# A change to a kernel

A Trainium2 kernel in Tile. Each change is traced through the code before it is run; then its result is given, and at the end why.

## The inputs

From the reference program:

~~~python
D_MODEL = 1024
BATCH = 1
SEQ = 256
DEPTH = 1
ATTN_HEADS = 8
HEAD_DIM = D_MODEL // 16
ATTN_WIDTH = ATTN_HEADS * HEAD_DIM
ROPE_DIM = HEAD_DIM // 4
ROPE_THETA = 500000.0
MOBA_BLOCK = 256
MOBA_TOP_K = 3
QUERY_CHUNK = 64
POOL_WINDOWS = (2, 4, 8, 16)
POOL_GROUPS = len(POOL_WINDOWS)
POOL_WIDTH = D_MODEL // 2
POOL_GROUP_DIM = POOL_WIDTH // POOL_GROUPS
N_BRANCHES = 2
IN_WIDTH = 3 * ATTN_WIDTH + POOL_WIDTH + N_BRANCHES * D_MODEL
D_FF = 2816
CONV_WIDTH = 3
EPS = 1e-6
NEG_INF = -1e30
kernel_name = "hybrid_moba_pool_convffn"
_drawn_inputs = setup_inputs
def setup_inputs(seed: int = 0) -> dict:
    key = jax.random.key(seed)
    ks = jax.random.split(key, 17)
    L = DEPTH
    f32 = jnp.float32
    def nrm(k, shape, scale):
        return jax.random.normal(k, shape, f32) * scale
    return {
        "x": nrm(ks[0], (BATCH, SEQ, D_MODEL), 1.0),
        "norm_mix_g": 1.0 + nrm(ks[1], (L, D_MODEL), 0.02),
        "w_in": nrm(ks[2], (L, D_MODEL, IN_WIDTH), D_MODEL ** -0.5),
        "b_gate": nrm(ks[3], (L, N_BRANCHES * D_MODEL), 0.1),
        "q_norm_g": 1.0 + nrm(ks[4], (L, HEAD_DIM), 0.02),
        "k_norm_g": 1.0 + nrm(ks[5], (L, HEAD_DIM), 0.02),
        "w_pool": nrm(ks[6], (L, POOL_GROUPS, POOL_GROUP_DIM, POOL_GROUP_DIM), POOL_GROUP_DIM ** -0.5),
        "pool_scale": 1.0 + nrm(ks[7], (L, POOL_WIDTH), 0.1),
        "w_branch_attn": nrm(ks[8], (L, ATTN_WIDTH, D_MODEL), ATTN_WIDTH ** -0.5),
        "w_branch_pool": nrm(ks[9], (L, POOL_WIDTH, D_MODEL), POOL_WIDTH ** -0.5),
        "w_out": nrm(ks[10], (L, D_MODEL, D_MODEL), D_MODEL ** -0.5),
        "norm_ffn_g": 1.0 + nrm(ks[11], (L, D_MODEL), 0.02),
        "w_up": nrm(ks[12], (L, D_MODEL, 2 * D_FF), D_MODEL ** -0.5),
        "conv_w": nrm(ks[13], (L, CONV_WIDTH, 2 * D_FF), CONV_WIDTH ** -0.5),
        "conv_b": nrm(ks[14], (L, 2 * D_FF), 0.02),
        "w_down": nrm(ks[15], (L, D_FF, D_MODEL), D_FF ** -0.5),
    }
def setup_inputs(seed=0):
    import zlib
    import numpy as np
    out = dict(_drawn_inputs(seed))
    spreads = {}
    factors = {'norm_mix_g': 4.839,
     'b_gate': 3.091,
     'q_norm_g': 8.0,
     'k_norm_g': 8.0,
     'norm_ffn_g': 4.003,
     'conv_b': 4.211}
    for name, (base, spread) in spreads.items():
        noise = np.random.default_rng([zlib.crc32(name.encode()), seed]).standard_normal(out[name].shape)
        drawn = base * np.exp(spread * noise) if base else spread * noise
        out[name] = __import__('jax').numpy.asarray(drawn.astype(out[name].dtype))
    for name, factor in factors.items():
        out[name] = (out[name] * factor).astype(out[name].dtype)
    return out
~~~

## The kernel

This version passes the check below.

~~~python
from contextlib import ExitStack
import concourse.bass as bass
import concourse.tile as tile
from concourse import mybir
from concourse.masks import make_identity
from concourse._compat import with_exitstack
F32 = mybir.dt.float32
F32R = mybir.dt.float32r
AF = mybir.ActivationFunctionType
ALU = mybir.AluOpType
AX = mybir.AxisListType
P = 128
S = 256
NT = S // P
D = 1024
KD = D // P
H = 8
DH = 64
AW = H * DH
KA = AW // P
PW = 512
NG = 4
WINDOWS = (2, 4, 8, 16)
FF = 2816
KF = FF // P
ROPE = 16
HALF = ROPE // 2
EPS = 1e-6
NEG = -1e30
CH = 2048
C_FFN = 0
C_BG = C_FFN + KD
C_PS = C_BG + 2 * KD
C_CW = C_PS + NG
C_CB = C_CW + 3 * 2 * KF
C_QG = C_CB + 2 * KF
C_KG = C_QG + DH
C_COS = C_KG + DH
C_SIN = C_COS + NT * ROPE
C_END = C_SIN + NT * ROPE
LAG = 3
WARM = 8
RAWBUFS = 4
WBUFS = 4
STAGGER = 1
AHEAD = 4
FFN_AHEAD = 6
XCUTS = (1, 2, 4, 6, 8)
@with_exitstack
def hybrid_layer_kernel(ctx: ExitStack, tc: tile.TileContext, xq_d, par_d, wkv_d, wpg_d,
                        wpool_d, wba_d, wbp_d, wout_d, wup_d, wdn_d, out_d):
    nc = tc.nc
    const = ctx.enter_context(tc.tile_pool(name="const", bufs=1))
    raw_p = ctx.enter_context(tc.tile_pool(name="raw", bufs=RAWBUFS))
    whi_p = ctx.enter_context(tc.tile_pool(name="whi", bufs=WBUFS))
    wlo_p = ctx.enter_context(tc.tile_pool(name="wlo", bufs=WBUFS))
    act = ctx.enter_context(tc.tile_pool(name="act", bufs=1))
    mm = ctx.enter_context(tc.tile_pool(name="mm", bufs=4, space=bass.MemoryType.PSUM))
    mixer = ExitStack()
    pairs = ExitStack()
    ps2 = pairs.enter_context(tc.tile_pool(name="ps2", bufs=2, space=bass.MemoryType.PSUM))
    tmp = mixer.enter_context(tc.tile_pool(name="tmp", bufs=2))
    def bank(name):
        return mm.tile([P, 512], F32, tag="mm", name=name)
    def high(hi, src, scale=1.0):
        nc.scalar.activation(hi, src, AF.Copy, scale=scale)
    def low(lo, hi, src, scale=None):
        if scale is None:
            nc.vector.tensor_tensor(lo, src, hi.bitcast(F32), ALU.subtract)
        else:
            nc.vector.scalar_tensor_tensor(lo, src, scale, hi.bitcast(F32), ALU.mult, ALU.subtract)
    def mm3(out, st, mv, start, stop, **kw):
        (sh, sl), (mh, ml) = st, mv
        nc.tensor.matmul(out, sh, mh, start=start, stop=False, **kw)
        nc.tensor.matmul(out, sh, ml, start=False, stop=False, **kw)
        nc.tensor.matmul(out, sl, mh, start=False, stop=stop, **kw)
    order = [("q", None)] * 2 + [("k", wkv_d[c]) for c in range(2)]
    order += [("v", wkv_d[2 + c]) for c in range(2)] + [("p", wpg_d[c]) for c in range(2)]
    order += [("g", wpg_d[2 + c]) for c in range(5)] + [("pool", wpool_d)]
    order += [("g", wpg_d[2 + c]) for c in range(5, KD)]
    order += [("bp", wbp_d[c]) for c in range(2)] + [("ba", wba_d[c]) for c in range(2)]
    order += [("o", wout_d[c]) for c in range(4)]
    for i in range(KF):
        order.append(("up", wup_d[i]))
        if i >= LAG and (i - LAG) % 2 == 0:
            order.append(("dn", wdn_d[(i - LAG) // 2]))
    order += [("dn", wdn_d[c]) for c in range((KF - LAG + 1) // 2, KF // 2)]
    raws, his, los = {}, {}, {}
    loaded = [2]
    def load(parts=1):
        c = loaded[0]
        if c == len(order):
            return
        loaded[0] += 1
        name, src = order[c]
        n = src.shape[-1]
        raws[c] = raw_p.tile([P, CH], F32, tag="raw", name=f"raw_{name}{c}")
        for i in range(parts):
            sl = slice(i * n // parts, (i + 1) * n // parts)
            nc.sync.dma_start(out=raws[c][:, sl], in_=src[:, sl])
    def raw(c, sl):
        return xq[:, 4 * c + sl.start // 512, S:] if order[c][0] == "q" else raws[c][:, sl]
    pieces = []
    for c, (name, src) in enumerate(order):
        n = CH if name == "q" else src.shape[-1]
        parts = 4 if name == "q" else 2 if n == CH else 1
        pieces += [(c, slice(i * n // parts, (i + 1) * n // parts), i == 0, i == parts - 1) for i in range(parts)]
    at = [0, 0]
    spent = set()
    def oldest():
        return next((c for c in range(len(order)) if c not in spent), len(order))
    def next_high():
        if at[0] < len(pieces):
            c, sl, first, _ = pieces[at[0]]
            if c - oldest() >= WBUFS:
                return
            at[0] += 1
            if first:
                his[c] = whi_p.tile([P, CH], F32R, tag="whi", name=f"hi_{order[c][0]}{c}")
                los[c] = wlo_p.tile([P, CH], F32R, tag="wlo", name=f"lo_{order[c][0]}{c}")
            high(his[c][:, sl], raw(c, sl))
    def next_low(eager=False):
        if at[1] < at[0] - STAGGER or at[0] == len(pieces) > at[1] or (at[1] < at[0] and eager):
            c, sl, _, last = pieces[at[1]]
            at[1] += 1
            low(los[c][:, sl], his[c][:, sl], raw(c, sl))
            if last and order[c][0] != "q":
                load()
    used = [0]
    def ahead(upto=0):
        next_high()
        next_low()
        if at[1] - sum(p[0] < used[0] for p in pieces) < upto:
            next_high()
            next_low()
    def chunk(name):
        c = used[0]
        used[0] += 1
        spent.update(i for i in range(c) if order[i][0] != "dn")
        assert order[c][0] == name and all(p[0] > c for p in pieces[at[1]:]), (name, order[c][0])
        return his[c], los[c]
    ones = const.tile([P, P], F32, name="ones")
    nc.vector.memset(ones, 1.0)
    xq_all = act.tile([P, KD + KD * (S + AW)], F32, name="xq")
    gmix = xq_all[:, 0:KD]
    xq = xq_all[:, KD:].rearrange("p (k c) -> p k c", c=S + AW)
    xT = xq[:, :, 0:S]
    xhi = act.tile([P, KD, S], F32R, tag="xhi", name="xhi")
    xlo = act.tile([P, KD, S], F32R, tag="xlo", name="xlo")
    par = const.tile([P, C_END], F32, name="par")
    scrap = const.tile([P, 1], F32, name="scrap")
    nc.scalar.activation(scrap, ones[:, 0:1], AF.Copy)
    cut = 0
    for k in XCUTS:
        end = KD + k * (S + AW)
        nc.sync.dma_start(out=xq_all[:, cut:end], in_=xq_d[:, cut:end])
        cut = end
    load(2)
    nc.sync.dma_start(out=par, in_=par_d)
    for _ in range(RAWBUFS - 1):
        load()
    warm = bank("ps_warm")
    for i in range(WARM):
        nc.tensor.matmul(warm[:, 0:P], ones, ones, start=True, stop=True)
    ident = const.tile([P, P], F32, name="ident")
    make_identity(nc, ident)
    mhalf = const.tile([P, H], F32, name="mhalf")
    nc.gpsimd.memset(mhalf, -0.5)
    mask = const.tile([P, 3, P], F32, name="mask")
    nc.gpsimd.memset(mask, 0.0)
    nc.gpsimd.affine_select(out=mask[:, 1:3, :], in_=mask[:, 1:3, :], compare_op=ALU.is_ge, fill=NEG,
                            base=0, pattern=[[0, 2], [-1, P]], channel_multiplier=1)
    rcnt = const.tile([P, 16], F32, name="rcnt")
    nc.gpsimd.iota(rcnt, pattern=[[1, 16]], base=1, channel_multiplier=0,
                   allow_small_or_imprecise_dtypes=True)
    nc.vector.reciprocal(rcnt, rcnt)
    for k in range(KD):
        if k == 0:
            nc.vector.tensor_scalar(xhi[:, k, :], xT[:, k, :], gmix[:, k:k + 1], None, op0=ALU.mult)
        else:
            high(xhi[:, k, :], xT[:, k, :], gmix[:, k:k + 1])
        low(xlo[:, k, :], xhi[:, k, :], xT[:, k, :], gmix[:, k:k + 1])
        next_high()
        next_low(eager=True)
    R1 = const.tile([P, S], F32, name="R1")
    rtok1 = const.tile([P, NT], F32, name="rtok1")
    R2 = const.tile([P, S], F32, name="R2")
    rtok2 = const.tile([P, NT], F32, name="rtok2")
    diag = const.tile([P, NT, P], F32, name="diag")
    def token_rms(pr, ss, rtok, name):
        for t in range(NT):
            nc.tensor.matmul(pr[:, t:t + 1], ss[:, t * P:(t + 1) * P], ones[:, 0:1], start=True, stop=True)
        v = const.tile([P, NT], F32, name=f"var_{name}")
        nc.vector.tensor_scalar(v, pr[:, 0:NT], 1.0 / D, EPS, op0=ALU.mult, op1=ALU.add)
        nc.gpsimd.tensor_tensor(rtok, v, mhalf[:, 0:NT], ALU.pow)
    def diagonal(rtok):
        for t in range(NT):
            nc.vector.tensor_scalar(diag[:, t, :], ident, rtok[:, t:t + 1], None, op0=ALU.mult)
    def spread_rms(pb, R):
        nc.tensor.matmul(pb, ones, diag.rearrange("p t c -> p (t c)"), start=True, stop=True)
        nc.vector.tensor_copy(R, pb)
    qkT = act.tile([P, 2, KA, S], F32, tag="qk", name="qkT")
    qT, kT = qkT[:, 0], qkT[:, 1]
    vn = act.tile([P, 2 * NT, AW], F32, tag="v", name="vn")
    x2 = vn.rearrange("p a b -> p (a b)")
    def squares(i):
        n = KD // 2
        nc.scalar.activation(x2[:, i * n * S:(i + 1) * n * S].rearrange("p (k s) -> p k s", s=S),
                             xT[:, i * n:(i + 1) * n, :], AF.Square)
    def sum_squares():
        n = KD // 2
        while n:
            nc.vector.tensor_tensor(x2[:, 0:n * S], x2[:, 0:n * S], x2[:, n * S:2 * n * S], ALU.add)
            n //= 2
    def project(name, hook):
        pt = [bank(f"ps_{name}{t}") for t in range(NT)]
        for k in range(KD):
            if k % 4 == 0:
                hi, lo = chunk(name)
            sl = slice((k % 4) * 512, (k % 4 + 1) * 512)
            for sx, wx in ((xhi, hi), (xlo, hi), (xhi, lo)):
                for t in range(NT):
                    nc.tensor.matmul(pt[t], sx[:, k, t * P:(t + 1) * P], wx[:, sl], start=k == 0 and sx is xhi and wx is hi,
                                     stop=k == KD - 1 and wx is lo)
            hook(k)
        return pt
    def norm_evacuate(pt, t, gcol, name):
        r = rtok1[:, t:t + 1]
        g = par[:, None, gcol:gcol + DH].to_broadcast([P, H, DH])
        p3 = pt.rearrange("p (h d) -> p h d", d=DH)
        qg = tmp.tile([P, 2, 3 * P], F32, tag="big", bufs=4, name=f"qg_{name}{t}")
        qg = qg.rearrange("p a b -> p (a b)")[:, 0:AW].rearrange("p (h d) -> p h d", d=DH)
        q2 = tmp.tile([P, H, DH], F32, tag="q2", bufs=1, name=f"q2_{name}{t}")
        nc.scalar.activation(q2, p3, AF.Square, scale=r)
        nc.vector.scalar_tensor_tensor(qg, p3, r, g, ALU.mult, ALU.mult)
        ss = tmp.tile([P, H], F32, tag="ss", name=f"ss_{name}{t}")
        nc.vector.tensor_reduce(ss, q2, axis=AX.X, op=ALU.add)
        nc.vector.tensor_scalar(ss, ss, 1.0 / DH, EPS, op0=ALU.mult, op1=ALU.add)
        rh = tmp.tile([P, H], F32, tag="rh", name=f"rh_{name}{t}")
        nc.gpsimd.tensor_tensor(rh, ss, mhalf[:, 0:H], ALU.pow)
        nc.gpsimd.tensor_tensor(qg, qg, rh[:, :, None].to_broadcast([P, H, DH]), ALU.mult)
        cos = par[:, None, C_COS + t * ROPE:C_COS + (t + 1) * ROPE].to_broadcast([P, H, ROPE])
        sin = par[:, None, C_SIN + t * ROPE:C_SIN + (t + 1) * ROPE]
        ta = tmp.tile([P, H, ROPE], F32, tag="ropea", name=f"ra_{name}{t}")
        tb = tmp.tile([P, H, ROPE], F32, tag="ropeb", name=f"rb_{name}{t}")
        nc.gpsimd.tensor_tensor(ta, qg[:, :, 0:ROPE], cos, ALU.mult)
        nc.gpsimd.tensor_tensor(tb[:, :, 0:HALF], qg[:, :, HALF:ROPE],
                                sin[:, :, 0:HALF].to_broadcast([P, H, HALF]), ALU.mult)
        nc.gpsimd.tensor_tensor(tb[:, :, HALF:ROPE], qg[:, :, 0:HALF],
                                sin[:, :, HALF:ROPE].to_broadcast([P, H, HALF]), ALU.mult)
        nc.gpsimd.tensor_tensor(qg[:, :, 0:ROPE], ta, tb, ALU.add)
        return qg
    def to_heads(qg, t, dst, name):
        pq = bank(f"ps_t{name}{t}")
        flat = qg.rearrange("p h d -> p (h d)")
        for j in range(KA):
            nc.tensor.transpose(pq[:, j * P:(j + 1) * P], flat[:, j * P:(j + 1) * P], ident)
        nc.scalar.activation(dst[:, :, t * P:(t + 1) * P], pq.rearrange("p (j c) -> p j c", c=P), AF.Copy)
    def on_q(k):
        if k % 2 == 1:
            next_high()
            if k > 1:
                next_low()
            if k in (3, 5):
                squares(k // 2 - 1)
            if k == 5:
                sum_squares()
    def on_k(k):
        if k % 2 == 1:
            ahead()
        if k == 3:
            stat.append(ps2.tile([P, 2, 512], F32, tag="ps2", name="ps_n1"))
            token_rms(stat[0][:, 0, :], x2, rtok1, "n1")
            diagonal(rtok1)
            qg.append(norm_evacuate(ptq[0], 0, C_QG, "q"))
        if k == 5:
            qg.append(norm_evacuate(ptq[1], 1, C_QG, "q"))
        if k == 6:
            spread_rms(stat[0][:, 1, 0:S], R1)
    def on_v(k):
        if k % 2 == 1:
            ahead()
        if k == 1:
            kg.append(norm_evacuate(ptk[0], 0, C_KG, "k"))
        if k == 3:
            kg.append(norm_evacuate(ptk[1], 1, C_KG, "k"))
    qg, kg, stat = [], [], []
    ptq = project("q", on_q)
    ptk = project("k", on_k)
    ptv = project("v", on_v)
    for t in range(NT):
        nc.scalar.activation(vn[:, t, :], ptv[t], AF.Copy, scale=rtok1[:, t:t + 1])
    for t in range(NT):
        to_heads(qg[t], t, qT, "q")
    due = {}
    clock = [0]
    def later(n, fn, *args):
        due.setdefault(clock[0] + n, []).append((fn, args))
    def tick():
        clock[0] += 1
        for fn, args in due.pop(clock[0], []):
            fn(*args)
    def feature_tile(w, c, name):
        hi, lo = w
        ps = bank(f"ps_{name}")
        for k in range(KD):
            sl = slice(k * 256 + c * P, k * 256 + (c + 1) * P)
            mm3(ps[:, 0:S], (hi[:, sl], lo[:, sl]), (xhi[:, k, :], xlo[:, k, :]), k == 0, k == KD - 1)
        return ps
    poolh = act.tile([P, NG, S], F32R, tag="poolh", name="poolh")
    pooll = act.tile([P, NG, S], F32R, tag="pooll", name="pooll")
    PAD = 16
    def pool_group(g, ps):
        w = WINDOWS[g]
        u = tmp.tile([P, PAD + S], F32, tag="pu", name=f"pu{g}")
        nc.gpsimd.memset(u[:, 0:PAD], 0.0)
        nc.vector.tensor_tensor(u[:, PAD:], ps[:, 0:S], R1, ALU.mult)
        cur, step = u, 1
        while step < w:
            nxt = tmp.tile([P, PAD + S], F32, tag=f"pw{step % 3}", bufs=2, name=f"pw{g}_{step}")
            nc.gpsimd.tensor_copy(nxt[:, 0:step], cur[:, 0:step])
            nc.gpsimd.tensor_tensor(nxt[:, step:], cur[:, step:], cur[:, 0:PAD + S - step], ALU.add)
            cur, step = nxt, 2 * step
        later(2, pool_mean, g, u, cur)
    def pool_mean(g, u, cur):
        w = WINDOWS[g]
        pl = tmp.tile([P, S], F32, tag="pl", name=f"pl{g}")
        nc.vector.scalar_tensor_tensor(pl, cur[:, PAD:], 1.0 / w, u[:, PAD:], ALU.mult, ALU.subtract)
        fix = tmp.tile([P, 16], F32, tag="fix", name=f"fix{g}")
        nc.vector.tensor_tensor(fix[:, 0:w - 1], cur[:, PAD:PAD + w - 1], rcnt[:, 0:w - 1], ALU.mult)
        nc.vector.tensor_tensor(pl[:, 0:w - 1], fix[:, 0:w - 1], u[:, PAD:PAD + w - 1], ALU.subtract)
        high(poolh[:, g, :], pl)
        later(1, low, pooll[:, g, :], poolh[:, g, :], pl)
    for b in range(2):
        w = chunk("p")
        for c in range(2):
            ps = feature_tile(w, c, f"u{b}{c}")
            tick()
            ahead()
            pool_group(2 * b + c, ps)
    for t in range(NT):
        to_heads(kg[t], t, kT, "k")
    ath = act.tile([P, KA, S], F32R, tag="ath", name="ath")
    atl = act.tile([P, KA, S], F32R, tag="atl", name="atl")
    gates = xq[:, :, S:].rearrange("p k (i s) -> p k i s", s=S)
    def gate(n):
        return gates[:, n // 2, n % 2, :]
    def scores(hp):
        ps = ps2.tile([P, 2, 512], F32, tag="ps2", name=f"ps_s{hp}")
        for j in range(2):
            rows = slice(j * DH, (j + 1) * DH)
            nc.tensor.matmul(ps[:, j, 0:S], qT[rows, hp, P:S], kT[rows, hp, :], start=True, stop=True)
            nc.tensor.matmul(ps[:, j, S:S + P], qT[rows, hp, 0:P], kT[rows, hp, 0:P], start=True, stop=True)
        sm = tmp.tile([P, 2, 3 * P], F32, tag="big", bufs=4, name=f"sm{hp}")
        nc.vector.tensor_tensor(sm, ps[:, :, 0:3 * P],
                                mask.rearrange("p a b -> p (a b)")[:, None, :].to_broadcast([P, 2, 3 * P]), ALU.add)
        mx = tmp.tile([P, 2, 2], F32, tag="mx", name=f"mx{hp}")
        nc.vector.tensor_reduce(mx[:, 1, :], sm[:, :, 0:S], axis=AX.X, op=ALU.max)
        nc.vector.tensor_reduce(mx[:, 0, :], sm[:, :, S:3 * P], axis=AX.X, op=ALU.max)
        nc.vector.tensor_scalar(mx, mx, -(DH ** -0.5), None, op0=ALU.mult)
        sums = tmp.tile([P, 2, 2], F32, tag="sums", name=f"sums{hp}")
        for j in range(2):
            for t, cols in ((1, slice(0, S)), (0, slice(S, 3 * P))):
                nc.scalar.activation(sm[:, j, cols], sm[:, j, cols], AF.Exp, bias=mx[:, t, j:j + 1],
                                     scale=DH ** -0.5, accum_out=sums[:, t, j:j + 1])
        later(3, weigh, hp, sm, sums)
    def weigh(hp, sm, sums):
        pp = ps2.tile([P, 2, 512], F32, tag="ps2", name=f"ps_p{hp}")
        for j in range(2):
            for b in range(3):
                nc.tensor.transpose(pp[:, j, b * P:(b + 1) * P], sm[:, j, b * P:(b + 1) * P], ident)
        rs = tmp.tile([P, 2, 2], F32, tag="rs", name=f"rs{hp}")
        nc.vector.reciprocal(rs, sums)
        pT = tmp.tile([P, 2, 3 * P], F32, tag="big", bufs=4, name=f"pT{hp}")
        nc.scalar.activation(pT, pp[:, :, 0:3 * P], AF.Copy)
        later(1, values, hp, pT, rs)
    def values(hp, pT, rs):
        po = bank(f"ps_o{hp}")
        pov = po[:, 0:2 * P].rearrange("p (t j d) -> p t j d", t=2, j=2)
        for j in range(2):
            h = 2 * hp + j
            cs = slice(h * DH, (h + 1) * DH)
            nc.tensor.matmul(pov[:, 0, j, :], pT[:, j, S:3 * P], vn[:, 0, cs], start=True, stop=True)
            nc.tensor.matmul(pov[:, 1, j, :], pT[:, j, 0:P], vn[:, 0, cs], start=True, stop=False)
            nc.tensor.matmul(pov[:, 1, j, :], pT[:, j, P:S], vn[:, 1, cs], start=False, stop=True)
        an = tmp.tile([P, 2, 2, DH], F32, tag="an", name=f"an{hp}")
        nc.vector.tensor_tensor(an, pov, rs[:, :, :, None].to_broadcast([P, 2, 2, DH]), ALU.mult)
        later(1, heads_out, hp, an)
    def heads_out(hp, an):
        pa = bank(f"ps_a{hp}")
        for t in range(NT):
            nc.tensor.transpose(pa[:, t * P:(t + 1) * P], an[:, t].rearrange("p j d -> p (j d)"), ident)
        high(ath[:, hp, :], pa[:, 0:S])
        low(atl[:, hp, :], ath[:, hp, :], pa[:, 0:S])
    waiting = list(range(KD, 2 * KD)) + list(range(KD))
    def sigmoids(n):
        for _ in range(min(n, len(waiting))):
            f = waiting.pop(0)
            nc.scalar.activation(gate(f), gate(f), AF.Sigmoid, bias=par[:, C_BG + f:C_BG + f + 1])
    def pool_maps():
        wph, wpl = chunk("pool")
        pm = ps2.tile([P, 2, 512], F32, tag="ps2", name="ps_m")
        for g in range(NG):
            sl = slice(g * P, (g + 1) * P)
            mm3(pm[:, g // 2, (g % 2) * S:(g % 2 + 1) * S], (wph[:, sl], wpl[:, sl]),
                (poolh[:, g, :], pooll[:, g, :]), True, True)
        for i in range(2):
            later(1 + i, pool_scaled, pm, (2 * i, 2 * i + 1))
    def pool_scaled(pm, gs):
        for g in gs:
            o = pm[:, g // 2, (g % 2) * S:(g % 2 + 1) * S]
            high(poolh[:, g, :], o, par[:, C_PS + g:C_PS + g + 1])
        for g in gs:
            o = pm[:, g // 2, (g % 2) * S:(g % 2 + 1) * S]
            low(pooll[:, g, :], poolh[:, g, :], o, par[:, C_PS + g:C_PS + g + 1])
    for n in range(2 * KD):
        if n % 4 == 0:
            scores(n // 4)
        if n == 10:
            pool_maps()
            ahead()
        b, c = n // 2, n % 2
        if c == 0:
            w = chunk("g")
        ps = feature_tile(w, c, f"g{n}")
        tick()
        ahead(AHEAD if n % 2 else 0)
        nc.vector.tensor_tensor(gate(n), ps[:, 0:S], R1, ALU.mult)
        if n >= 2 * KD - 2:
            sigmoids(3)
    def branch(src, oph, opl, j, w):
        hi, lo = w
        ps = bank(f"ps_b{src}{j}")
        for k in range(4):
            sl = slice(k * 512 + (j % 4) * P, k * 512 + (j % 4 + 1) * P)
            mm3(ps[:, 0:S], (hi[:, sl], lo[:, sl]), (oph[:, k, :], opl[:, k, :]), k == 0, k == 3)
        return ps
    for j in range(KD):
        if j % 4 == 0:
            w = chunk("bp")
        ps = branch("p", poolh, pooll, j, w)
        if j % 2 == 1:
            tick()
            ahead()
        if j in (4, 6):
            ahead()
        sigmoids(2)
        nc.vector.tensor_tensor(gate(KD + j), ps[:, 0:S], gate(KD + j), ALU.mult)
    mixer.close()
    tmp = ctx.enter_context(tc.tile_pool(name="ffn", bufs=2))
    mh = act.tile([P, KD, S], F32R, tag="qk", name="mh")
    ml = act.tile([P, KD, S], F32R, tag="v", name="ml")
    pend = []
    for j in range(KD):
        if j % 4 == 0:
            w = chunk("ba")
        ps = branch("a", ath, atl, j, w)
        if j in (1, 3):
            ahead()
        nc.vector.tensor_tensor(gate(j), ps[:, 0:S], gate(j), ALU.mult)
        nc.gpsimd.tensor_tensor(gate(j), gate(j), gate(KD + j), ALU.add)
        high(mh[:, j, :], gate(j))
        if j:
            low(ml[:, j - 1, :], mh[:, j - 1, :], gate(j - 1))
    low(ml[:, KD - 1, :], mh[:, KD - 1, :], gate(KD - 1))
    hhi = act.tile([P, KD, S], F32R, tag="xhi", name="hhi")
    hlo = act.tile([P, KD, S], F32R, tag="xlo", name="hlo")
    ss2 = tmp.tile([P, S], F32, tag="ss2", bufs=1, name="ss2")
    def tile_part(w, opers, c, ps, ks):
        hi, lo = w
        oph, opl = opers
        for k in ks:
            sl = slice(k * 256 + c * P, k * 256 + (c + 1) * P)
            mm3(ps[:, 0:S], (hi[:, sl], lo[:, sl]), (oph[:, k, :], opl[:, k, :]), k == 0, k == KD - 1)
    def residual(j, ps):
        nc.vector.tensor_tensor(xT[:, j, :], ps[:, 0:S], xT[:, j, :], ALU.add)
        g = par[:, C_FFN + j:C_FFN + j + 1]
        high(hhi[:, j, :], xT[:, j, :], g)
        if j == 0:
            nc.gpsimd.tensor_tensor(ss2, xT[:, j, :], xT[:, j, :], ALU.mult)
        else:
            s2 = tmp.tile([P, S], F32, tag="s2", name=f"s2_{j}")
            nc.gpsimd.tensor_tensor(s2, xT[:, j, :], xT[:, j, :], ALU.mult)
            nc.gpsimd.tensor_tensor(ss2, ss2, s2, ALU.add)
        ahead(AHEAD if j % 2 == 0 else 0)
        low(hlo[:, j, :], hhi[:, j, :], xT[:, j, :], g)
    nc.scalar.activation(scrap, ones[:, 0:1], AF.Silu)
    for b in range(4):
        w = chunk("o")
        ps = [bank(f"ps_out{b}{c}") for c in range(2)]
        if b == 0:
            for ks in (range(KD - 1), range(KD - 1, KD)):
                for c in range(2):
                    tile_part(w, (mh, ml), c, ps[c], ks)
            residual(0, ps[0])
            residual(1, ps[1])
        else:
            for c in range(2):
                tile_part(w, (mh, ml), c, ps[c], range(KD))
                residual(2 * b + c, ps[c])
    acch, accl = {}, {}
    def taps(u, f, c):
        cw = [par[:, C_CW + j * 2 * KF + f:C_CW + j * 2 * KF + f + 1] for j in range(3)]
        nc.vector.scalar_tensor_tensor(c[:, 1:S], u[:, 0:S - 1], cw[1], c[:, 1:S], ALU.mult, ALU.add)
        nc.vector.scalar_tensor_tensor(c[:, 2:S], u[:, 0:S - 2], cw[0], c[:, 2:S], ALU.mult, ALU.add)
    def normed(ps, f, name):
        u = tmp.tile([P, S], F32, tag="u", bufs=4, name=f"u_{name}")
        nc.vector.tensor_tensor(u, ps[:, 0:S], R2, ALU.mult)
        c = tmp.tile([P, S], F32, tag="cv", bufs=5, name=f"c_{name}")
        cw = par[:, C_CW + 2 * 2 * KF + f:C_CW + 2 * 2 * KF + f + 1]
        nc.scalar.activation(c, u, AF.Identity, scale=cw, bias=par[:, C_CB + f:C_CB + f + 1])
        return u, c
    def gate_done(i, uc):
        taps(uc[0], i, uc[1])
        nc.scalar.activation(uc[1], uc[1], AF.Silu)
    def value_done(i, g, uc):
        taps(uc[0], KF + i, uc[1])
        nc.gpsimd.tensor_tensor(uc[1], g[1], uc[1], ALU.mult)
        acch[i] = tmp.tile([P, S], F32R, tag="ah", bufs=LAG + 2, name=f"ah{i}")
        accl[i] = tmp.tile([P, S], F32R, tag="al", bufs=LAG + 2, name=f"al{i}")
        high(acch[i], uc[1])
        return uc[1]
    acc = []
    wd = {}
    def down(i, ms):
        if i % 2 == 0 and i // 2 not in wd:
            wd[i // 2] = chunk("dn")
        hi, lo = wd[i // 2]
        for m in ms:
            sl = slice((i % 2) * D + m * P, (i % 2) * D + (m + 1) * P)
            o = acc[m // 2][:, (m % 2) * S:(m % 2 + 1) * S]
            first = i == 0 and m % 2 == 0
            nc.tensor.matmul(o, hi[:, sl], acch[i], start=first, stop=False, skip_group_check=True)
            nc.tensor.matmul(o, hi[:, sl], accl[i], start=False, stop=False, skip_group_check=True)
            nc.tensor.matmul(o, lo[:, sl], acch[i], start=False, stop=i == KF - 1, skip_group_check=True)
        if i % 2 == 1 and len(ms) == KD:
            spent.add(next(c for c in his if his[c] is hi))
    def finish(i, act_i):
        nc.gpsimd.tensor_tensor(accl[i], act_i, acch[i].bitcast(F32), ALU.subtract)
    def up_tile(w, c, i):
        ps = bank(f"ps_up{i}_{c}")
        tile_part(w, (hhi, hlo), c, ps, range(KD))
        return ps
    w0 = chunk("up")
    ps0 = [bank(f"ps_up0_{c}") for c in range(2)]
    for ks in (range(KD - 1), range(KD - 1, KD)):
        for c in range(2):
            tile_part(w0, (hhi, hlo), c, ps0[c], ks)
    ahead()
    ahead()
    stat = ps2.tile([P, 2, 512], F32, tag="ps2", name="ps_n2")
    token_rms(stat[:, 0, :], ss2, rtok2, "n2")
    ahead()
    w = chunk("up")
    ps = [bank("ps_up1_0")]
    tile_part(w, (hhi, hlo), 0, ps[0], range(6))
    diagonal(rtok2)
    spread_rms(stat[:, 1, 0:S], R2)
    tile_part(w, (hhi, hlo), 0, ps[0], range(6, KD))
    ug = normed(ps0[0], 0, "g0")
    uv = normed(ps0[1], KF, "v0")
    gate_done(0, ug)
    done = value_done(0, ug, uv)
    for i in range(1, KF):
        if i > 1:
            w = chunk("up")
            ps = [up_tile(w, 0, i)]
        ug = normed(ps[0], i, f"g{i}")
        if i > 1:
            ahead()
        finish(i - 1, done)
        ps.append(up_tile(w, 1, i))
        uv = normed(ps[1], KF + i, f"v{i}")
        gate_done(i, ug)
        ahead()
        if i >= LAG:
            if i == LAG:
                pairs.close()
                down_p = ctx.enter_context(tc.tile_pool(name="down", bufs=1, space=bass.MemoryType.PSUM))
                acc += [down_p.tile([P, 512], F32, name=f"ps_d{n}") for n in range(4)]
            down(i - LAG, range(KD))
            ahead(FFN_AHEAD)
        done = value_done(i, ug, uv)
    finish(KF - 1, done)
    for i in range(KF - LAG, KF - 2):
        down(i, range(KD))
        ahead()
        ahead()
    for m in (0, 2, 4, 6, 1, 3, 5, 7):
        for i in (KF - 2, KF - 1):
            down(i, (m,))
        o = acc[m // 2][:, (m % 2) * S:(m % 2 + 1) * S]
        nc.vector.tensor_tensor(xT[:, m, :], o, xT[:, m, :], ALU.add)
        nc.sync.dma_start(out=out_d[:, m, :], in_=xT[:, m, :])
    last = {}
    for i in nc.cur_bb.bb.instructions:
        if i.engine in last:
            tc.add_manual_dep(i, last[i.engine].name,
                              mybir.DependencyInfo(mybir.DependencyClass.NoSync, mybir.DependencyReason.DATA),
                              reason="program order")
        last[i.engine] = i
def _tiles(np, w, cols):
    k, n = w.shape
    return w.reshape(k // P, P, n // cols, cols).transpose(2, 1, 0, 3)
def _layout(np, x, norm_mix_g, w_in, b_gate, q_norm_g, k_norm_g, w_pool, pool_scale, w_branch_attn,
            w_branch_pool, w_out, norm_ffn_g, w_up, conv_w, conv_b, w_down):
    def cols(v):
        return v.reshape(-1, P).T
    def every(v):
        return np.broadcast_to(v.reshape(1, -1), (P, v.size))
    w_in = w_in[0]
    wqkv = _tiles(np, w_in[:, :3 * AW], AW)
    xT = x[0].T.reshape(KD, P, S).transpose(1, 0, 2)
    xq = np.concatenate([cols(norm_mix_g[0]),
                         np.concatenate([xT, wqkv[0]], axis=2).reshape(P, -1)], axis=1)
    wkv = wqkv[1:].reshape(2, P, 2, CH).transpose(0, 2, 1, 3).reshape(4, P, CH)
    wpg = _tiles(np, w_in[:, 3 * AW:], 256).reshape(-1, P, CH)
    up = w_up[0].reshape(D, 2, KF, P).transpose(0, 2, 1, 3).reshape(D, 2 * FF)
    f = np.float32
    inv = np.power(f(500000.0), -(np.arange(HALF, dtype=f) / f(HALF))).astype(f)
    ang = np.arange(S, dtype=f)[:, None] * inv[None, :]
    cos, sin = np.cos(ang).astype(f), np.sin(ang).astype(f)
    cc = np.concatenate([cos, cos], 1).reshape(NT, P, ROPE).transpose(1, 0, 2).reshape(P, -1)
    ss = np.concatenate([-sin, sin], 1).reshape(NT, P, ROPE).transpose(1, 0, 2).reshape(P, -1)
    par = np.concatenate([cols(norm_ffn_g[0]), cols(b_gate[0]), cols(pool_scale[0]),
                          cols(conv_w[0]), cols(conv_b[0]),
                          every(q_norm_g[0]), every(k_norm_g[0]), cc, ss], axis=1)
    return {
        "xq": xq,
        "par": par,
        "wkv": wkv,
        "wpg": wpg,
        "wpool": w_pool[0].transpose(1, 0, 2).reshape(P, NG * P),
        "wba": _tiles(np, w_branch_attn[0], 512).reshape(2, P, CH),
        "wbp": _tiles(np, w_branch_pool[0], 512).reshape(2, P, CH),
        "wout": _tiles(np, w_out[0], 256).reshape(4, P, CH),
        "wup": _tiles(np, up, 256).reshape(KF, P, CH),
        "wdn": w_down[0].reshape(KF // 2, 2, P, D).transpose(0, 2, 1, 3).reshape(KF // 2, P, CH),
    }
def kernel(**inputs):
    import numpy as np
    import concourse.bacc as bacc
    from concourse.bass_utils import run_bass_kernel_spmd
    nc = bacc.Bacc("TRN2", target_bir_lowering=False, num_devices=1)
    arrays, args = {}, []
    for name, a in _layout(np, **{k: np.asarray(v) for k, v in inputs.items()}).items():
        a = np.ascontiguousarray(a)
        arrays[f"in_{name}"] = a
        args.append(nc.dram_tensor(f"in_{name}", a.shape, mybir.dt.from_np(a.dtype), kind="ExternalInput").ap())
    args.append(nc.dram_tensor("out_T", (P, KD, S), F32, kind="ExternalOutput").ap())
    with tile.TileContext(nc) as tc:
        hybrid_layer_kernel(tc, *args)
    r = run_bass_kernel_spmd(nc, [arrays], core_ids=[0])
    got = r.results[0]["out_T"]
    return np.ascontiguousarray(got.transpose(2, 1, 0).reshape(1, S, D))
~~~

## The check

Each version is built for the chip and then run in the instruction-level simulator with its race detector on. The run must end, and the outputs must be finite and agree with the reference within bounds. A version can fail by a data race, a semaphore race, a deadlock, NaN or inf, wrong values, a read of memory that it has not written, or a refusal by the build. The simulator fills memory that was never written with NaN and refuses most reads of bytes that still belong to an earlier tile. Tile gives a tile its slot at its first write; tiles of one tag take their slots in the order in which the code first writes them, while other ready work may be reordered; a deadlock over slots is found when the kernel is built.

## Change 1, to the kernel above

~~~diff
--- before.py
+++ after.py
@@ -45,6 +45,8 @@
 STAGGER = 1
 AHEAD = 4
 FFN_AHEAD = 6
+SHIFT = (0, 4, 8, 12, 16, 32, 48, 64, 80, 96, 112, 128, 160, 192)
+SPAN = S + 4
 XCUTS = (1, 2, 4, 6, 8)
 @with_exitstack
 def hybrid_layer_kernel(ctx: ExitStack, tc: tile.TileContext, xq_d, par_d, wkv_d, wpg_d,
@@ -116,8 +118,11 @@
                 return
             at[0] += 1
             if first:
-                his[c] = whi_p.tile([P, CH], F32R, tag="whi", name=f"hi_{order[c][0]}{c}")
-                los[c] = wlo_p.tile([P, CH], F32R, tag="wlo", name=f"lo_{order[c][0]}{c}")
+                name = order[c][0]
+                turn = sum(order[i][0] == name for i in range(c))
+                off = SHIFT[turn % len(SHIFT)] // 4 if name in ("up", "dn", "g", "o") else 0
+                his[c] = whi_p.tile([P, CH + max(SHIFT) // 4], F32R, tag="whi", name=f"hi_{name}{c}")[:, off:off + CH]
+                los[c] = wlo_p.tile([P, CH + max(SHIFT) // 4], F32R, tag="wlo", name=f"lo_{name}{c}")[:, off:off + CH]
             high(his[c][:, sl], raw(c, sl))
     def next_low(eager=False):
         if at[1] < at[0] - STAGGER or at[0] == len(pieces) > at[1] or (at[1] < at[0] and eager):
@@ -145,8 +150,8 @@
     gmix = xq_all[:, 0:KD]
     xq = xq_all[:, KD:].rearrange("p (k c) -> p k c", c=S + AW)
     xT = xq[:, :, 0:S]
-    xhi = act.tile([P, KD, S], F32R, tag="xhi", name="xhi")
-    xlo = act.tile([P, KD, S], F32R, tag="xlo", name="xlo")
+    xhi = act.tile([P, KD, SPAN], F32R, tag="xhi", name="xhi")[:, :, 0:S]
+    xlo = act.tile([P, KD, SPAN], F32R, tag="xlo", name="xlo")[:, :, 0:S]
     par = const.tile([P, C_END], F32, name="par")
     scrap = const.tile([P, 1], F32, name="scrap")
     nc.scalar.activation(scrap, ones[:, 0:1], AF.Copy)
@@ -241,8 +246,8 @@
         nc.gpsimd.tensor_tensor(qg, qg, rh[:, :, None].to_broadcast([P, H, DH]), ALU.mult)
         cos = par[:, None, C_COS + t * ROPE:C_COS + (t + 1) * ROPE].to_broadcast([P, H, ROPE])
         sin = par[:, None, C_SIN + t * ROPE:C_SIN + (t + 1) * ROPE]
-        ta = tmp.tile([P, H, ROPE], F32, tag="ropea", name=f"ra_{name}{t}")
-        tb = tmp.tile([P, H, ROPE], F32, tag="ropeb", name=f"rb_{name}{t}")
+        ta = tmp.tile([P, H, ROPE], F32, tag="ropea", bufs=1, name=f"ra_{name}{t}")
+        tb = tmp.tile([P, H, ROPE], F32, tag="ropeb", bufs=1, name=f"rb_{name}{t}")
         nc.gpsimd.tensor_tensor(ta, qg[:, :, 0:ROPE], cos, ALU.mult)
         nc.gpsimd.tensor_tensor(tb[:, :, 0:HALF], qg[:, :, HALF:ROPE],
                                 sin[:, :, 0:HALF].to_broadcast([P, H, HALF]), ALU.mult)
@@ -324,7 +329,7 @@
         later(2, pool_mean, g, u, cur)
     def pool_mean(g, u, cur):
         w = WINDOWS[g]
-        pl = tmp.tile([P, S], F32, tag="pl", name=f"pl{g}")
+        pl = tmp.tile([P, S], F32, tag="pl", bufs=1, name=f"pl{g}")
         nc.vector.scalar_tensor_tensor(pl, cur[:, PAD:], 1.0 / w, u[:, PAD:], ALU.mult, ALU.subtract)
         fix = tmp.tile([P, 16], F32, tag="fix", name=f"fix{g}")
         nc.vector.tensor_tensor(fix[:, 0:w - 1], cur[:, PAD:PAD + w - 1], rcnt[:, 0:w - 1], ALU.mult)
@@ -463,8 +468,8 @@
         if j:
             low(ml[:, j - 1, :], mh[:, j - 1, :], gate(j - 1))
     low(ml[:, KD - 1, :], mh[:, KD - 1, :], gate(KD - 1))
-    hhi = act.tile([P, KD, S], F32R, tag="xhi", name="hhi")
-    hlo = act.tile([P, KD, S], F32R, tag="xlo", name="hlo")
+    hhi = act.tile([P, KD, SPAN], F32R, tag="xhi", name="hhi")[:, :, 0:S]
+    hlo = act.tile([P, KD, SPAN], F32R, tag="xlo", name="hlo")[:, :, 0:S]
     ss2 = tmp.tile([P, S], F32, tag="ss2", bufs=1, name="ss2")
     def tile_part(w, opers, c, ps, ks):
         hi, lo = w
~~~

### Trace

1. The diff, hunk by hunk.
 - New constants `SHIFT` (14 values, maximum 192) and `SPAN = 260`.
 - `next_high`: the `whi` and `wlo` tiles grow from 2048 to 2096 F32R elements. The stored object becomes a view starting at `off`.
 - `xhi`, `xlo`: row pitch goes from 256 to 260, viewed as `[:, :, 0:S]`.
 - `ropea`, `ropeb`: slots 2 to 1.
 - `pl`: slots 2 to 1.
 - `hhi`, `hlo`: the same pitch as `xhi`, `xlo`, whose tags they share.

2. Offsets. `off = SHIFT[turn % len(SHIFT)] // 4`, for "up", "dn", "g" and "o" only.
 - First "up": turn 0, off 0. Second: turn 1, off 1 (4 bytes).
 - "up" turn 13: 192 // 4 = 48, so columns 48:2096, exactly the tile's end. Turn 21 gives index 7, off 16.
 - "dn" turn 10 gives index 10, off 28.
 - No view runs out of its tile.

 Alignment: the Trainium skill's page on SBUF requires a start at a multiple of the element size. F32R is 4 bytes, so off 1 is legal for ScalarE and VectorE writes and for the TensorE read. q, k and v, which are moving operands in `project`, keep off 0.

3. Do any identity tests break on views? `spent.add(next(c for c in his if his[c] is hi))` compares with the object that `chunk` returned from `his[c]`, and both are the same stored view. In `project`, `sx is xhi and wx is hi` compares the same Python objects too. `start` is therefore still true once per bank at k = 0. `name` is a local of `next_high`. These hold.

4. Who writes the bytes that are read? `high(his[c][:, sl], ...)` and `low(los[c][:, sl], his[c][:, sl], ...)` go through the same views as the matmuls. The columns outside the view are neither written nor read. For `xhi`, k = 0..7 and columns 0..255 are written, and columns 256..259 are never sliced. `hhi` has the same layout. No unwritten read follows.

5. Space per partition, growth against saving.
 - `whi` and `wlo`: 48 * 4 * 4 slots = 768 bytes each, 1536 together.
 - `xhi` and `xlo`: 8 * 4 * 4 = 128 each, 256 together. Growth is 1792.
 - Saved: `ropea` 512, `ropeb` 512, `pl` 1024, 2048 together.

 The mixer phase shrinks by 256 bytes. In the FFN phase the temporaries are 22 KiB (`ss2` 1, `s2` 2, `u` 4, `cv` 5, `ah` 5, `al` 5). The mixer temporaries come to 25,408 bytes after the change, so the later phase is smaller. Space is no obstacle.

6. `ropea` and `ropeb` with one slot. In `norm_evacuate`, `ta` is written by GpSimd and last read by `nc.gpsimd.tensor_tensor(qg[:, :, 0:ROPE], ta, tb, ALU.add)`. `tb` has the same last reader. All of this is inside one call, with nothing deferred. The next call's first write comes after that add on the same queue, so each slot is free in program order. q0, q1, k0 and k1 follow each other with no overlap.

7. `pl` with one slot: is the last reader of one instance written before the first write of the next? `pool_mean` writes `pl`, reads it in `high(poolh[:, g, :], pl)`, then defers its last reader: `later(1, low, pooll[:, g, :], poolh[:, g, :], pl)`. Two instances may overlap, so the clock needs running by hand. `later` appends to `due[clock + n]`; `tick` increments and runs that list in append order.
 - Group 0: tick to 1; `pool_group(0)` appends mean0 to due[3].
 - Group 1: tick to 2; `pool_group(1)` appends mean1 to due[4].
 - Group 2: tick to 3 runs mean0. It writes pl0 and appends low0 to due[4], which is now [mean1, low0]. `pool_group(2)` appends mean2 to due[5].
 - Group 3: tick to 4 runs mean1 first, then low0. mean1 opens with VectorE `scalar_tensor_tensor(pl, ...)`, the first write of pl1. Only afterwards is low0, a VectorE `tensor_tensor` reading pl0, traced.

 The pattern repeats at tick 5: mean2, then low1.

8. With two slots, pl1 takes the second slot, low0 follows, and pl2 at tick 5 finds pl0 released. That explains why the original is sound. With one slot, pl1's first write needs the release of pl0, and that release needs low0.

9. Could the scheduler lift low0 above pl1's write? The kernel's last loop walks all instructions and calls `tc.add_manual_dep(i, last[i.engine].name, ...)` with the reason "program order". Every VectorE instruction depends on the VectorE instruction before it. Both the pl1 write (`nc.vector.scalar_tensor_tensor`) and low0 (`nc.vector.tensor_tensor`) are VectorE, so low0 stands behind pl1's write through that chain. The cycle is: pl1 write, release of pl0, low0, pl1 write. No reordering opens it, and no other slot exists under tag "pl".

10. Remaining users of the changed names: `feature_tile`, `pool_maps`, `branch`, `tile_part` and `down` slice the views at most to column 2047, within bounds. `residual` writes `hhi[:, j, :]` after the last `xhi` reader in the "g" tiles. That order is as before and closes without a new wait.

11. Weighing. The shifted views, the wider pitch, the space and the rope tags all close. The `pl` tag does not: its single slot is asked for by mean1 while low0, ordered later on the same engine, still holds it. The cycle is present on every schedule and should appear while slots are assigned in the build. The forecast is a deadlock.

Verdict before the run: it deadlocks (chance of passing: 3 in 100).

### Result

The version deadlocked.

~~~text
DeadlockException: Deadlock detected!
Tile pl1_606 (needed by I-607, InstTensorScalarPtr from kernel.py::333) is waiting for a slot of tag 'pl' of pool 'tmp' (bufs=1); all of that tag's slots are held by pl0_557.
Tile pu3_615 (needed by I-616, InstMemset from kernel.py::321) is waiting for a slot of tag 'pu' of pool 'tmp' (bufs=2); all of that tag's slots are held by pu1_523, pu2_569.
Tile raw_pool13_696 (needed by I-697, InstDMACopy from kernel.py::102) is waiting for a slot of tag 'raw' of pool 'raw' (bufs=4); all of that tag's slots are held by raw_g10_427, raw_g11_488, raw_g12_567, raw_g9_363.
If the tiles on a line above must be live at the same time, raise bufs= for their tag or give some of them another tag.
  line 656, in kernel: with tile.TileContext(nc) as tc:
~~~

## Trying a fix

Step 7 found it: pl1_606, needed by I-607, is mean1's first write; pl0_557 awaits low0 under bufs=1. The pu3_615 and raw_pool13_696 lines follow from that stall. The last pl read must precede the next mean; tracing it inside pool_mean keeps the single slot.

~~~diff
--- before.py
+++ after.py
@@ -336,5 +336,5 @@
         nc.vector.tensor_tensor(pl[:, 0:w - 1], fix[:, 0:w - 1], u[:, PAD:PAD + w - 1], ALU.subtract)
         high(poolh[:, g, :], pl)
-        later(1, low, pooll[:, g, :], poolh[:, g, :], pl)
+        low(pooll[:, g, :], poolh[:, g, :], pl)
     for b in range(2):
         w = chunk("p")
~~~

Each pl is now written, read by high and read for the last time by low within one pool_mean call, so pl1 finds pl0 released. VectorE waits there for a ScalarE copy traced earlier, which adds no cycle. Space stays 256 bytes below the original mixer phase. The remaining risk is a fault hidden by the first, such as the views shifted by 4 bytes; steps 2 to 4 speak against one. Chance of passing: 92 in 100.

The patched version passed the check.

The run confirms that reading pl for the last time inside `pool_mean` frees the single slot in time, for the check; the patched version was not run on a chip. The patch cures the fault and keeps every line of the change. It gives up the one-tick gap in which VectorE could work between `high` and `low`. Dropping `bufs=1` from `pl` instead would cost 1024 bytes and is untried here.

## Why change 1 failed

A tile's slot passes on only after its last reader, so with one slot that reader must be ordered before the next tile's first write. This follows from Tile's slot rule and the closing loop's `reason="program order"`, which fixes VectorE to the order in which the code emits. Before the change the pool's `bufs=2` covered the overlap of two neighbouring groups, so the deferred `low` could safely come after the next mean.

On a chip. The build stops while the instructions are being ordered, so no program exists and nothing reaches a chip.

The trace in hindsight. Steps 7 to 9 decided the case and hold: the order within `due[4]`, the single slot, and the VectorE chain that forbids lifting low0.

Step 5's recounts agree: growth 1536 + 256 = 1792 bytes, saving 512 + 512 + 1024 = 2048, and mixer temporaries of 25,408 bytes when small tiles are padded to 32 bytes.

The first result could not test the values that the shifted views, the wider pitch and the single-slot rope tags lead to, because the build stopped. The patched version keeps all of them unchanged and passes the check, which agrees with steps 2 to 6 and 10 taken together, though no run tested one of those hunks alone.

To carry over. When a tag's slot count is cut, follow the order in which the code really emits, deferred calls included, and check that the last use of each tile never has to wait, through its data or its engine's order, for the first write that needs its slot again. Where both sit on one engine held to program order, the last use must be emitted first.
